# A change to a kernel

A Trainium2 kernel in Tile. Each change is traced through the code before it is run; then its result is given, and at the end why.

## The inputs

From the reference program:

~~~python
D_MODEL = 2048
BATCH = 1
SEQ = 256
DEPTH = 2
GRID_W = 64
HEAD_DIM = 128
N_MIX_HEADS = 12
N_KV_HEADS = 4
N_MEM_HEADS = 4
N_MEM = 256
NA_WIN_H = 8
NA_WIN_W = 16
Q_BLOCK = 128
D_FF = 4 * D_MODEL
ROPE_THETA = 10000.0
EPS = 1e-6
N_MIXERS = 2
N_A_LAYERS = (DEPTH + 1) // N_MIXERS
N_B_LAYERS = DEPTH // N_MIXERS
MIX_WIDTH = N_MIX_HEADS * HEAD_DIM
KV_WIDTH = N_KV_HEADS * HEAD_DIM
MEM_WIDTH = N_MEM_HEADS * HEAD_DIM
A_IN_WIDTH = 3 * MIX_WIDTH + MEM_WIDTH
B_IN_WIDTH = MIX_WIDTH + 2 * KV_WIDTH + MEM_WIDTH
CAT_WIDTH = MIX_WIDTH + MEM_WIDTH
kernel_name = "hybrid_natten_axialgqa_encoder"
_drawn_inputs = setup_inputs
def setup_inputs(seed: int = 0) -> dict:
    key = jax.random.key(seed)
    ks = jax.random.split(key, 16)
    f32 = jnp.float32
    def dense(k, shape, fan_in):
        return jax.random.normal(k, shape, f32) * (fan_in ** -0.5)
    def gain(k, shape):
        return 1.0 + 0.02 * jax.random.normal(k, shape, f32)
    return {
        "x": jax.random.normal(ks[0], (BATCH, SEQ, D_MODEL), f32),
        "mem": jax.random.normal(ks[1], (BATCH, N_MEM, D_MODEL), f32),
        "mem_norm": gain(ks[2], (D_MODEL,)),
        "attn_norm": gain(ks[3], (DEPTH, D_MODEL)),
        "mlp_norm": gain(ks[4], (DEPTH, D_MODEL)),
        "a_w_in": dense(ks[5], (N_A_LAYERS, D_MODEL, A_IN_WIDTH), D_MODEL),
        "a_rpb": 0.1 * jax.random.normal(ks[6], (N_A_LAYERS, N_MIX_HEADS, 2 * NA_WIN_H - 1, 2 * NA_WIN_W - 1), f32),
        "b_w_in": dense(ks[7], (N_B_LAYERS, D_MODEL, B_IN_WIDTH), D_MODEL),
        "b_q_norm": gain(ks[8], (N_B_LAYERS, HEAD_DIM)),
        "b_k_norm": gain(ks[9], (N_B_LAYERS, HEAD_DIM)),
        "w_mem_kv": dense(ks[10], (DEPTH, D_MODEL, 2 * MEM_WIDTH), D_MODEL),
        "w_o": dense(ks[11], (DEPTH, CAT_WIDTH, D_MODEL), CAT_WIDTH),
        "w_up": dense(ks[12], (DEPTH, D_MODEL, D_FF), D_MODEL),
        "w_down": dense(ks[13], (DEPTH, D_FF, D_MODEL), D_FF),
        "final_norm": gain(ks[14], (D_MODEL,)),
    }
def setup_inputs(seed=0):
    import zlib
    import numpy as np
    out = dict(_drawn_inputs(seed))
    spreads = {}
    factors = {'mem_norm': 8.0,
     'attn_norm': 7.34,
     'a_rpb': 3.061,
     'b_q_norm': 8.0,
     'b_k_norm': 8.0,
     'final_norm': 2.789}
    for name, (base, spread) in spreads.items():
        noise = np.random.default_rng([zlib.crc32(name.encode()), seed]).standard_normal(out[name].shape)
        drawn = base * np.exp(spread * noise) if base else spread * noise
        out[name] = __import__('jax').numpy.asarray(drawn.astype(out[name].dtype))
    for name, factor in factors.items():
        out[name] = (out[name] * factor).astype(out[name].dtype)
    return out
~~~

## The kernel

This version passes the check below. Parts that the changes do not touch are left out, as marked.

~~~python
import math
from contextlib import ExitStack
import numpy as np
import concourse.bass as bass
import concourse.tile as tile
from concourse import mybir
from concourse._compat import with_exitstack
F32 = mybir.dt.float32
F32R = mybir.dt.float32r
BF16 = mybir.dt.bfloat16
AF = mybir.ActivationFunctionType
ALU = mybir.AluOpType
AX = mybir.AxisListType
P = 128
D = 2048
SEQ = 256
NT = SEQ // P
KT = D // P
DFF = 8192
HD = 128
NH = 12
NKV = 4
NMH = 4
GRID_W = 64
WIN_H, WIN_W = 8, 16
ROWS = SEQ // GRID_W
THETA = 10000.0
EPS = 1e-6
SCALE = HD**-0.5
CH = 2048
HALF = CH // 2
FIRST_CHUNKS = 3
PARTS = 8
# ... lines 34 to 39 stand in the diff
C_COS = 0
C_SIN = C_COS + NT * HD
C_QN = C_SIN + NT * HD
C_KN = C_QN + HD
C_END = C_KN + HD
XW = KT * SEQ
G_MEM, G_A0, G_A1, G_M0, G_M1 = range(5)
BJ = ROWS + 2
class Work:
    def __init__(self, kind, src, acts, first, begins, last, start, done):
# ... lines 50 to 55 stand in the diff
        self.run, self.after, self.stages, self.ahead = run, after, (load, pre, prep), ahead
@with_exitstack
def encoder_kernel(ctx: ExitStack, tc: tile.TileContext, t: dict, out: bass.AP):
    nc = tc.nc
    pools = {}
    def opened(name, side="left", space=None, bufs=1):
        kw = {"space": space} if space else {}
        manager = tc.tile_pool(name=name, bufs=bufs, side=side, reuse_waits="tile", **kw)
        pools[name] = manager, manager.__enter__()
# ... lines 65 to 68 left out
    const = opened("const")
    keep = opened("keep")
    small = opened("small", bufs=3)
    dram = opened("dram", space=bass.MemoryType.DRAM)
    class at:
        pass
    def open_sums():
        at.acc = opened("ps_acc", space=bass.MemoryType.PSUM, bufs=4)
        at.att = opened("ps_att", space=bass.MemoryType.PSUM, bufs=4)
# ... lines 78 to 88 stand in the diff
    mem0 = h.rearrange("p a b -> p (a b)")
    raws = [at.ring.tile([P, CH], F32, tag="raw", bufs=4, name=f"raw{c}") for c in range(FIRST_CHUNKS)]
    for j in range(8):
        s = slice(j * 512, (j + 1) * 512)
        nc.sync.dma_start(mem0[:, s], t["memT"][:, s])
        if j % 2 == 0:
            s = slice(j * 256, (j + 2) * 256)
            for c in range(FIRST_CHUNKS):
                nc.sync.dma_start(raws[c][:, s], t["w_km0"][c][:, s])
# ... lines 98 to 104 left out
    def gain(which, k):
        return gains[:, which * KT + k : which * KT + k + 1]
    box: dict = {}
    plan: list = []
    state = {"tick": 0}
    pending: list = []
    order: list[Grain] = []
    def halves_of(w):
# ... lines 113 to 124 stand in the diff
            if hf == 0:
                w.start(w)
            hi, lo = tiles.pop(hf)
            if w.kind == "S":
                s_products(w, hf * (KT // 2), KT // 2, hi, lo)
            else:
                for i in range(NT):
                    m_products(w, w.first + 2 * hf, 2, i, hi, lo, w.begins and hf == 0, w.last and hf == 1)
        def after():
            if w.last:
                w.done(w)
            if w.early == "last":
                to_work()
# ... lines 138 to 143 stand in the diff
        s = slice(STILL_AT // 4, STILL_AT // 4 + HALF) if kind == "S" else slice(0, HALF)
        return tuple(at.ring.tile([P, HALF + 64], F32R, tag=n, bufs=4, name=n)[:, s] for n in ("hi", "lo"))
    pin = tc.keep_in_program_order
    def later(n, fn, *args):
        pending.append((state["tick"] + n, fn, args))
    def tick():
        state["tick"] += 1
        while True:
# ... lines 152 to 156 left out
    def m_products(w, k0, nk, i, hi, lo, begins, ends, keep_order=False):
        acts = w.acts
        for j in range(nk):
# ... lines 160 to 162 left out
            first = nc.tensor.matmul(w.ps[i], ah, hi[:, s], start=st, stop=False)
            if keep_order:
                pin(first)
            nc.tensor.matmul(w.ps[i], ah, lo[:, s], start=False, stop=False)
            nc.tensor.matmul(w.ps[i], al, hi[:, s], start=False, stop=sp)
    def s_products(w, k0, nk, hi, lo):
        acts, ps = w.acts(), w.ps[:, :SEQ]
        for j in range(nk):
# ... lines 171 to 173 left out
            nc.tensor.matmul(ps, hi[:, s], acts[:, k, :SEQ], start=n == 0, stop=False)
            nc.tensor.matmul(ps, hi[:, s], acts[:, k, SEQ:], start=False, stop=False)
            nc.tensor.matmul(ps, lo[:, s], acts[:, k, :SEQ], start=False, stop=n == KT - 1)
    def begin():
        box["memT"] = at.cat.tile([P, KT, 512], F32R, tag="cat", name="memT")
        tiles = {}
        for w in plan[:FIRST_CHUNKS]:
            w.start(w)
        for q in range(4):
            for k in range(4 * q, 4 * q + 4):
                split_pair(box["memT"], mem0[:, k * SEQ : (k + 1) * SEQ], G_MEM, k)
                if k % 4 == 0:
                    for c, w in enumerate(plan[:FIRST_CHUNKS]):
                        if q % 2 == 0:
                            tiles[c] = new_half("S")
                        s = slice(q % 2 * 512, q % 2 * 512 + 512)
                        split(*(x[:, s] for x in tiles[c]), raws[c][:, q * 512 : (q + 1) * 512])
            for c, w in enumerate(plan[:FIRST_CHUNKS]):
                s = slice(q % 2 * 512, q % 2 * 512 + 512)
                s_products(w, 4 * q, 4, *(x[:, s] for x in tiles[c]))
        for w in plan[:FIRST_CHUNKS]:
            w.done(w)
    def run_all():
        begin()
        for w in plan[FIRST_CHUNKS:]:
            order.extend([w] if isinstance(w, Grain) else halves_of(w))
        reached = [0, 0, 0]
        def ahead(n):
            for stage in range(3):
                while reached[stage] < len(order) and reached[stage] < n + order[reached[stage]].ahead[stage]:
# ... lines 204 to 207 left out
        for i in range(4):
            tick()
            ahead(min(i - 2, 0))
        for n, g in enumerate(order):
            ahead(n)
            g.run()
            if g.after:
                g.after()
            tick()
    def add_s(src, acts, done):
        def start(w):
            w.ps = at.acc.tile([P, 512], F32, tag="acc", name="ps_s")
        plan.append(Work("S", src, acts, 0, True, True, start, done))
# ... lines 221 to 224 left out
    def add_ms(blocks, acts, order, banks=None):
        ps = {}
        for n, (b, c) in enumerate(order):
# ... lines 228 to 234 left out
            plan.append(Work("M", blocks[b][0][c], acts, c * 4, begins, last, start, blocks[b][1]))
    def split(dst_hi, dst_lo, src):
        first = nc.scalar.activation(dst_hi, src, AF.Copy)
        return first, nc.vector.tensor_tensor(dst_lo, src, dst_hi.bitcast(F32), op=ALU.subtract)
    def rstd_of(ss, n, name):
        w = ss.shape[-1]
        v = small.tile([P, w], F32, tag="rs_v", name=f"{name}_v")
        nc.vector.tensor_scalar(v, ss, 1.0 / n, EPS, op0=ALU.mult, op1=ALU.add)
# ... lines 243 to 245 left out
    def transposed(dst, src, ks, which):
        for a in range(0, len(ks), 2):
            pt = at.att.tile([P, 2, SEQ], F32, tag="att", name="pt_n")
            for b, k in enumerate(ks[a : a + 2]):
                for i in range(NT):
                    nc.tensor.transpose(pt[:, b, i * P : (i + 1) * P], src(i, k), ident)
            for b, k in enumerate(ks[a : a + 2]):
                last = split_pair(dst, pt[:, b, :], which, k)
        return last
    def split_pair(dst, src, which, k):
        g = gain(which, k)
        first = nc.scalar.activation(dst[:, k, :SEQ], src, AF.Copy, scale=g)
# ... lines 258 to 264 stand in the diff
        nc.tensor.matmul(pt[:, :SEQ], ones, dg.rearrange("p a b -> p (a b)"), start=True, stop=True)
        nc.vector.tensor_copy(res, pt[:, :SEQ])
    def summed(ps, name, row, factor=1.0):
# ... lines 268 to 273 stand in the diff
            i = NT - 1 - s
            qh, ql = qT[:, i * P : (i + 1) * P], qT[:, SEQ + i * P : SEQ + (i + 1) * P]
# ... lines 276 to 282 stand in the diff
            over = bass.AP(tensor=bias.tensor, offset=bias.offset,
                           ap=[bias.ap[0], [2 * GRID_W, NT], [1, SEQ]])
            nc.vector.tensor_tensor(sc, sc_ps, over, op=ALU.add)
        src = sc_ps if bias is None else sc
        nc.vector.tensor_reduce(nm, src, axis=AX.X, op=ALU.max, negate=True)
        for s in range(NT):
            nc.scalar.activation(sc[:, s, :], src[:, s, :], AF.Exp, bias=nm[:, s : s + 1],
                                 accum_out=sm[:, s : s + 1])
        rs = small.tile([P, NT], F32, tag="rs", name="rs")
        nc.vector.reciprocal(rs, sm)
        for s in range(NT):
            if factor is None:
                nc.vector.tensor_scalar(sc[:, s, :], sc[:, s, :], rs[:, s : s + 1], None, op0=ALU.mult)
            else:
                i = NT - 1 - s
# ... lines 298 to 303 stand in the diff
            i = NT - 1 - s
            for k in range(NT):
                nc.tensor.transpose(pt[:, k, i * P : (i + 1) * P], sc[:, s, k * P : (k + 1) * P], ident)
# ... lines 307 to 335 stand in the diff
        return lambda: box[name]
    def wide(name, at=0):
        room = keep.tile([P, KT * 512 + P], F32R, tag="wide", name=name)
        return room[:, at // 4 : at // 4 + KT * 512].rearrange("p (a b) -> p a b", b=512)
    def keys(name):
        return at.work.tile([P, NMH, 512], F32R, tag="keys", bufs=1, name=name)
    def values(tag, name, bufs=None):
        return at.work.tile([P, 2, NT, 512], F32R, tag=tag, bufs=bufs, name=name)
    def head_of(v, hd):
        return lambda part, kt: v[:, part, kt, hd * HD : (hd + 1) * HD]
    def put_value(dst, ps, r):
        nc.scalar.activation(dst[:, 0], ps, AF.Copy, scale=r)
        nc.vector.scalar_tensor_tensor(dst[:, 1], ps, r, dst[:, 0].bitcast(F32), op0=ALU.mult, op1=ALU.subtract)
# ... lines 349 to 351 left out
    mem_k = dram.tile([P, NMH, 512], F32, name="mem_k")
    mem_v = dram.tile([P, NT, 2, 512], F32, name="mem_v")
    def km_done(layer, hd):
        def f(w):
            if layer == 0:
                later((12, 12, 13, 8)[hd], put, w)
            else:
                put(w)
        def put(w):
            s = summed(w.ps, "km", box["mem_row"])
            if layer == 0:
                if hd == 0:
                    box["km"] = keys("km")
                split(box["km"][:, hd, :SEQ], box["km"][:, hd, SEQ:], s)
            else:
                k = at.work.tile([P, 512], F32R, tag="b_y2", name="km_w")
                split(k[:, :SEQ], k[:, SEQ:], s)
                nc.sync.dma_start(mem_k[:, hd, :], k.bitcast(F32))
        return f
    def vm_done(layer):
        def f(w):
            if layer == 0:
# ... lines 374 to 376 left out
            for i in range(NT):
                v = at.work.tile([P, 2, 512], F32R, tag="pT", name="vm_w")
# ... lines 379 to 387 left out
    def add_mem(layer):
        for hd in range(NMH):
            add_s(t[f"w_km{layer}"][hd], get("memT"), km_done(layer, hd))
        add_m([t[f"w_vm{layer}"][c] for c in range(4)], parts_of("memT"), vm_done(layer), layer == 0)
    mem_sq = at.work.tile([P, 512], F32, tag="b_o", bufs=3, name="mem_sq")
    def mem_squares(j):
# ... lines 394 to 396 left out
        else:
            y = at.work.tile([P, 512], F32, tag="b_y", name="mem_y")
            pin(nc.scalar.activation(y, m, AF.Square))
            nc.vector.tensor_tensor(mem_sq, mem_sq, y, op=ALU.add)
    def mem_stats():
# ... lines 402 to 406 left out
        box["mem_col"] = keep.tile([P, NT], F32, name="mem_col")
        nc.vector.tensor_copy(box["mem_col"], rstd_of(pt[:, :NT], D, "mem"))
        box["mem_row"] = at.work.tile([P, SEQ], F32, tag="mem_row", bufs=1, name="mem_row")
        along_free(box["mem_col"], box["mem_row"])
    def x_load():
        for i in range(NT):
            pin(nc.sync.dma_start(h[:, i, :], t["x"][i * P : (i + 1) * P, :]))
        box["xT"] = []
        for a in range(2):
            y = at.work.tile([P, 8, SEQ], F32, tag="l4", name="xT")
            pin(nc.sync.dma_start(y.rearrange("p a b -> p (a b)"), t["xT"][:, a * XW // 2 : (a + 1) * XW // 2]))
            box["xT"].append(y)
    def x_stats():
        ss = small.tile([P, NT], F32, tag="ss0", name="x_ss")
        for i in range(NT):
            for b in range(4):
                sq = at.work.tile([P, 512], F32, tag="b_y2", name="sq")
                nc.scalar.activation(sq, h[:, i, b * 512 : (b + 1) * 512], AF.Square, accum_out=ssq[0][:, i, b : b + 1])
        nc.vector.tensor_reduce(ss, ssq[0], axis=AX.X, op=ALU.add)
        box["x_col"] = keep.tile([P, NT], F32, name="x_col")
        box["x_mean"] = keep.tile([P, NT], F32, name="x_mean")
        nc.vector.tensor_scalar(box["x_mean"], ss, 1.0 / D, EPS, op0=ALU.mult, op1=ALU.add)
# ... lines 429 to 435 stand in the diff
            box["nT"] = wide("nT0", 480)
        for k in (2 * j, 2 * j + 1):
            split_pair(box["nT"], box["xT"][k // 8][:, k % 8, :], G_A0, k)
    add_mem(0)
    add_mem(1)
    GH = 4
    def a_v_done(g):
        def f(w):
            box["v", g] = values("l4", "va")
            put_values(box["v", g], w.ps, box["x_col"])
        return f
    def a_q_done(hd):
        def f(w):
            q = at.work.tile([P, 512], F32R, tag="b_y", name="qT")
            s = summed(w.ps, "q", box["x_row"], SCALE)
            split(q[:, :SEQ], q[:, SEQ:], s)
            box["q", hd] = q
        return f
    def a_k_done(hd):
        def f(w):
            k = at.work.tile([P, 512], F32R, tag="b_y2", name="kT")
            s = summed(w.ps, "k", box["x_row"])
            split(k[:, :SEQ], k[:, SEQ:], s)
# ... lines 459 to 465 stand in the diff
            if hd == 0:
                box["cat"] = at.cat.tile([P, KT, 512], F32R, tag="cat", name="cat0")
            q = at.work.tile([P, 512], F32R, tag="b_y", name="qmT")
            s = summed(w.ps, "qm", box["x_row"], SCALE)
            split(q[:, :SEQ], q[:, SEQ:], s)
            attention([(q, box["km"][:, hd, :], None, head_of(box["vm"], hd), NH + hd, box["cat"])], 1,
                      factor=box["x_col"])
        return f
    for hd in range(NMH):
        add_s(t["w_aqm"][hd], get("nT"), a_qm_done(hd))
    for g in range(NH // GH):
        add_m([t["w_av"][g * 4 + c] for c in range(4)], parts_of("nT"), a_v_done(g))
        for hd in range(g * GH, (g + 1) * GH):
            add_s(t["w_aq"][hd], get("nT"), a_q_done(hd))
            add_s(t["w_ak"][hd], get("nT"), a_k_done(hd))
    def sum_squares(which, i, nb):
        sq = at.side.tile([P, 512], BF16, tag="junk", bufs=1, name="sq")
        nc.scalar.activation(sq, h[:, i, nb * 512 : (nb + 1) * 512], AF.Square,
                             accum_out=ssq[which][:, i, nb : nb + 1])
    def mean_square(which, n, name):
        s = small.tile([P, NT], F32, tag="ss0", name="ss_t")
        nc.vector.tensor_reduce(s, ssq[which][:, :, :n], axis=AX.X, op=ALU.add)
        v = keep.tile([P, NT], F32, tag=name, name=name)
        nc.vector.tensor_scalar(v, s, 1.0 / (n * 512), EPS, op0=ALU.mult, op1=ALU.add)
# ... lines 490 to 494 left out
    def o_done(layer, nb):
        which = 2 * layer
        def guard():
            box["near"] = mean_square(which, GUARD, "near")
            box["scale"] = keep.tile([P, NT], F32, tag="scale", name="scale")
            nc.gpsimd.tensor_tensor(box["scale"], box["near"], mhalf[:, :NT], op=ALU.pow)
            box["hT"] = wide(f"hT{layer}")
        def begun():
            y = at.side.tile([P, NT, 512], F32, tag="T", bufs=2, name="h_s")
# ... lines 504 to 506 left out
        def scaled(b):
            y = at.side.tile([P, NT, 512], F32, tag="T", bufs=2, name="h_s")
# ... lines 509 to 511 left out
            transposed(box["hT"], lambda i, k: y[:, i, k % 4 * P : (k % 4 + 1) * P],
                       list(range(b * 4, b * 4 + 4)), (G_M0, G_M1)[layer])
        def inv():
            v = mean_square(which, 4, "full")
            box["inv"] = keep.tile([P, NT], F32, tag="inv", name="inv")
            nc.vector.reciprocal(v, v)
            nc.vector.tensor_tensor(box["inv"], v, box["near"], op=ALU.mult)
            box["ninv"] = keep.tile([P, NT], F32, tag="ninv", name="ninv")
            nc.vector.tensor_scalar(box["ninv"], box["inv"], -1.0, None, op0=ALU.mult)
        def f(w):
            if nb == 0:
                closed("work")
                at.side = opened("side", side="right")
            def add():
                for i in range(NT):
                    hs = h[:, i, nb * 512 : (nb + 1) * 512]
                    nc.vector.tensor_tensor(hs, w.ps[i], hs, op=ALU.add)
            def squares():
                for i in range(NT):
                    sum_squares(which, i, nb)
            if nb < 3:
                add()
                squares()
            if nb == GUARD - 1:
                later(1, guard)
                for b in range(GUARD):
                    later(2 + 2 * b, scaled, b)
                later(7, begun)
            if nb == 3:
                y = box["begun"]
                for i in range(NT):
                    nc.vector.scalar_tensor_tensor(y[:, i, :], w.ps[i], box["scale"][:, i : i + 1], y[:, i, :],
                                                   op0=ALU.mult, op1=ALU.add)
                box["ready"] = transposed(box["hT"], lambda i, k: y[:, i, k % 4 * P : (k % 4 + 1) * P],
                                          list(range(12, KT)), (G_M0, G_M1)[layer])
                later(4, past, add)
                later(6, past, squares)
                later(8, past, inv)
        return f
    def add_o_still(layer):
        heads = [*range(NH, KT), *range(NH)]
        works = []
        for n in range(KT):
            def start(w):
                w.ps = at.acc.tile([P, 512], F32, tag="acc", name="ps_s")
# ... lines 557 to 587 stand in the diff
            v = mean_square(2 * layer, 4, "full")
            box["inv"] = keep.tile([P, NT], F32, tag="inv", name="inv")
            nc.vector.reciprocal(v, v)
            nc.vector.tensor_tensor(box["inv"], v, box["x_mean"], op=ALU.mult)
# ... lines 592 to 601 stand in the diff
                closed("work")
# ... lines 603 to 618 stand in the diff
            if n:
                order = [(b, c) for b in range(2) for c in range(4)]
            else:
                order = [(b, c) for b in range(2) for c in (first, second)]
                order += [(b, c) for c in (third, late) for b in range(2)]
            add_ms([([t[f"w_o{layer}"][nb * 4 + c] for c in range(4)], o_done(layer, nb)) for nb in (n, n + 1)],
                   parts_of("cat"), order)
    FIRST = ("p3", 6, 0), ("p1", 0, 1), ("p2", 2, 2)
    SECOND = ("p5", 3, 0), ("p7", 4, 1), ("p6", 5, 2), ("p4", 1, 3)
    def u_products(ps, k0, nk, hi, lo):
        acts = box["hT"]
        for j in range(nk):
            k = k0 + j
            s = slice(j * P, (j + 1) * P)
            nc.tensor.matmul(ps, hi[:, s], acts[:, k, :SEQ], start=k == 0, stop=False)
            nc.tensor.matmul(ps, hi[:, s], acts[:, k, SEQ:], start=False, stop=False)
            nc.tensor.matmul(ps, lo[:, s], acts[:, k, :SEQ], start=False, stop=k == KT - 1)
    def half_of_side(raw, hf, place=0):
        s = slice(place // 4, place // 4 + HALF)
        tiles = tuple(at.side.tile([P, HALF + 64], F32R, tag=n, bufs=2, name=n)[:, s] for n in ("uh", "ul"))
        box.setdefault("splits", []).append(split(*tiles, raw[:, hf * HALF : (hf + 1) * HALF]))
        return tiles
    def loaded(src, tag):
        raw = at.side.tile([P, CH], F32, tag=tag, bufs=2, name=f"raw_{tag}")
        nc.sync.dma_start(raw, src)
        return raw
    def up_grains(layer, part, m):
        own = {}
        def load():
            own["raw"] = loaded(t[f"w_up{layer}"][part * PK + m], "U")
        def prep(hf):
            own[hf] = half_of_side(own["raw"], hf)
        def run(hf):
            if hf == 0:
                if part == 0:
                    own["ps"] = at.acc.tile([P, 512], F32, tag="acc", name="ps_u")[:, :SEQ]
                else:
                    if part == 1 and m == 0:
                        closed("ps_att", "ps_acc")
                        at.sums = opened("ps_sums", space=bass.MemoryType.PSUM)
                        box["ps"] = {}
                    own["ps"] = at.sums.tile([P, 512], F32, tag="up", name="ps_u")[:, :SEQ]
            u_products(own["ps"], hf * (KT // 2), KT // 2, *own.pop(hf))
        def after():
            if part == 0 and m == 0:
                closed("cat", "ring")
# ... lines 665 to 667 left out
            squared(layer, part, m, own["ps"])
        return [Grain(lambda: run(0), None, load, None, lambda: prep(0), SOON),
                Grain(lambda: run(1), after, None, None, lambda: prep(1), SOON)]
    def squared(layer, part, m, ps):
        e = m % 2
        if e == 0:
            box["c"] = at.mlp.tile([P, 8, P], F32, tag="c", bufs=2, name="c")
# ... lines 675 to 680 left out
        if part == PARTS - 1:
            a = at.mlp.tile([P, 2, 4, P], F32R, tag="a", bufs=6, name="a_p")
            split(a[:, 0], a[:, 1], c[:, :4])
        else:
            for d, x, y, op in ((4, 2, 0, ALU.subtract), (5, 1, 0, ALU.add), (6, 5, 2, ALU.subtract),
                                (7, 3, 6, ALU.subtract)):
                nc.vector.tensor_tensor(c[:, d, :], c[:, x, :], c[:, y, :], op=op)
            a = at.mlp.tile([P, 2, 7, P], F32R, tag="a", bufs=6, name="a_s")
            split(a[:, 0], a[:, 1], c[:, 1:])
        box["a", part, m // 2] = a
        if part == PARTS - 1 and m == PK - 1 and layer == 1:
            later(2, load_gf)
    def down_grains(layer, part, n, begins, ends):
        q, j = part % 2 ^ n // STEPS, n % STEPS
        own = {}
        def load():
            src = t[f"w_pair{layer}"][(part * 2 + q) * STEPS + j]
            own["b"] = at.side.tile([P, 3 * 512], F32, tag="b", bufs=2, name="b")
            nc.sync.dma_start(own["b"], src[:, : 3 * 512])
            own["t"] = at.side.tile([P, 4, 512], F32, tag="T", bufs=2, name="t")
            nc.sync.dma_start(own["t"][:, 0, :], src[:, 3 * 512 :])
# ... lines 702 to 705 left out
        def pre():
            s = own["t"]
            nc.vector.tensor_tensor(s[:, 1, :], s[:, 0, :], block(0), op=ALU.add)
            nc.gpsimd.dma_start(s[:, 0, :], block(1), accum_op=ALU.add)
        def prep_first():
            own["first"] = tuple(at.mlp.tile([P, 3 * 512], F32R, tag=x, name=x) for x in ("bh", "bl"))
            split(*own["first"], own["b"])
        def prep_second():
            s = own["t"]
            nc.vector.tensor_tensor(s[:, 2, :], s[:, 1, :], block(1), op=ALU.add)
            nc.vector.tensor_tensor(s[:, 3, :], s[:, 2, :], block(2), op=ALU.add)
            own["second"] = tuple(at.mlp.tile([P, CH], F32R, tag=x, name=x) for x in ("th", "tl"))
            split(*own["second"], s.rearrange("p a b -> p (a b)"))
        def run(which, products):
            hi, lo = own.pop(which)
            a = box["a", part, j]
            for name, ai, bi in products:
                if begins:
                    box["ps"][name] = at.sums.tile([P, 512], F32, tag=name, name=name)
                ps, s = box["ps"][name], slice(bi * 512, (bi + 1) * 512)
                nc.tensor.matmul(ps, a[:, 0, ai, :], hi[:, s], start=begins, stop=False)
                nc.tensor.matmul(ps, a[:, 0, ai, :], lo[:, s], start=False, stop=False)
                nc.tensor.matmul(ps, a[:, 1, ai, :], hi[:, s], start=False, stop=ends)
        def after(products):
# ... lines 730 to 732 left out
        def after_second():
            after(SECOND)
            if ends:
                box["z_set"].add(q)
            if ends and (part, n) in FOLDS:
                folded(q)
        return [Grain(lambda: run("first", FIRST), lambda: after(FIRST), load, behind(pre), behind(prep_first), SOON),
                Grain(lambda: run("second", SECOND), after_second, None, None, behind(prep_second), SOON)]
    def columns_of(i, q, b):
        return h[:, i, q * 1024 + b * 512 : q * 1024 + (b + 1) * 512]
    def add_scaled(hs, src, factor):
        nc.vector.scalar_tensor_tensor(hs, src, factor, hs, op0=ALU.mult, op1=ALU.add)
    def taken(q, name):
        ps, inv = box["ps"][name], box["inv"]
# ... lines 747 to 751 left out
        if q in box["z_set"]:
            nc.vector.tensor_tensor(z, ps, z, op=ALU.add)
# ... lines 754 to 768 left out
    def plain_grains(layer, nb):
# ... lines 770 to 775 left out
        def prep(c, hf):
            if c == 0:
                own[c, hf] = half_of_side(own[0], hf, MOVING_AT)
            else:
                own[c, hf] = tuple(at.mlp.tile([P, HALF], F32R, tag="bt"[hf] + x, name=f"{x}_p") for x in "hl")
                split(*own[c, hf], own[1][:, hf * HALF : (hf + 1) * HALF])
# ... lines 782 to 787 left out
        def run(n):
            if last:
                return
            c, hf, k0, nk = PIECES[n]
            if n == 0:
                begin()
            for i in range(NT):
                m_products(w, k0, nk, i, *own[c, hf], n == 0, n == 3)
        def after():
# ... lines 797 to 812 left out
    def add_mlp(layer):
        for m in range(PK):
            plan.extend(up_grains(layer, 0, m))
        for x, (p, n) in enumerate(STEPS_OF):
            begins = x == 0 or HALF_OF[x - 1] != HALF_OF[x]
            ends = x == len(STEPS_OF) - 1 or HALF_OF[x + 1] != HALF_OF[x]
            up, down = up_grains(layer, p + 1, n), down_grains(layer, p, n, begins, ends)
            plan.extend((up[0], down[0], up[1], down[1]))
        for nb in range(4):
            plan.extend(plain_grains(layer, nb))
    def load_gf():
        box["gf"] = keep.tile([P, D], F32, tag="wide", name="gf")
        nc.sync.dma_start(box["gf"], bass.AP(tensor=t["gf"].tensor, offset=t["gf"].offset, ap=[[0, P], [1, D]]))
    def times_gf(nb):
        s = slice(nb * 512, (nb + 1) * 512)
        for i in range(NT):
            nc.vector.tensor_tensor(h[:, i, s], h[:, i, s], box["gf"][:, s], op=ALU.mult)
    def down_done(layer, nb):
        def f(w):
            for i in range(NT):
                add_scaled(h[:, i, nb * 512 : (nb + 1) * 512], w.ps[i], box["inv"][:, i : i + 1])
            for i in range(NT):
                sum_squares(2 * layer + 1, i, nb)
            if layer == 1:
                later(1, times_gf, nb)
# ... lines 838 to 840 left out
            later(1, transposed, box["nT"], lambda i, k: h[:, i, k * P : (k + 1) * P],
                  list(range(nb * 4, nb * 4 + 4)), G_A1)
            if nb == 3:
                closed("mlp")
                open_ring()
                def norm():
                    box["rstd"] = keep.tile([P, NT], F32, name="rstd1")
                    v = mean_square(1, 4, "full")
                    nc.gpsimd.tensor_tensor(box["rstd"], v, mhalf[:, :NT], op=ALU.pow)
                later(2, norm)
        return f
    def finish(w, i):
        last = slice(D - 512, D)
        hs = h[:, i, last]
        nc.vector.scalar_tensor_tensor(hs, w.ps[i], box["inv"][:, i : i + 1], hs, op0=ALU.mult, op1=ALU.add)
        sum_squares(3, i, 3)
        s = small.tile([P, 1], F32, tag="ss0", name="ss_f")
        nc.vector.tensor_reduce(s, ssq[3][:, i, :], axis=AX.X, op=ALU.add)
        r = rstd_of(s, D, "fin")
        nc.vector.scalar_tensor_tensor(hs, hs, r, box["gf"][:, last], op0=ALU.mult, op1=ALU.mult)
        for a in range(3):
            p = h[:, i, a * 512 : (a + 1) * 512]
            if a == 2:
                nc.vector.tensor_scalar(p, p, r, None, op0=ALU.mult)
# ... lines 865 to 871 left out
    def rope_tables(name, c, factor=1.0):
        cst = box["cst"]
        g = cst[:, c : c + HD]
        cg = at.work.tile([P, NT, HD], F32, tag="cos", bufs=1, name=f"cos_{name}")
        sg = at.work.tile([P, NT, HD], F32, tag="sin", bufs=1, name=f"sin_{name}")
        gs = g.rearrange("p (a b c) -> p a b c", a=2, b=2)
        for i in range(NT):
            pin(nc.vector.scalar_tensor_tensor(cg[:, i, :], cst[:, C_COS + i * HD : C_COS + (i + 1) * HD], factor, g,
                                               op0=ALU.mult, op1=ALU.mult))
            s = cst[:, C_SIN + i * HD : C_SIN + (i + 1) * HD].rearrange("p (a b c) -> p a b c", a=2, b=2)
            d = sg[:, i, :].rearrange("p (a b c) -> p a b c", a=2, b=2)
            for b in range(2):
                pin(nc.vector.scalar_tensor_tensor(d[:, :, b, :], s[:, :, b, :], factor, gs[:, :, 1 - b, :],
                                                   op0=ALU.mult, op1=ALU.mult))
        box["rope"] = (cg, sg)
    def rope_load():
        box["cst"] = at.work.tile([P, C_END], F32, tag="l4", name="cst")
        pin(nc.sync.dma_start(box["cst"], t["cst"]))
        later(4, rope_tables, "k", C_KN)
    def heads_T(src, nh, dst):
        for a in range(0, nh, 2):
            pt = at.att.tile([P, 2, SEQ], F32, tag="att", name="pt_h")
            for b in range(2):
                for i in range(NT):
                    nc.tensor.transpose(pt[:, b, i * P : (i + 1) * P],
                                        src[i][:, (a + b) * HD : (a + b + 1) * HD], ident)
            split(dst[:, a : a + 2, :SEQ], dst[:, a : a + 2, SEQ:], pt)
    def normed_heads(w):
        cg, sg = box["rope"]
        outs = []
        for i in range(NT):
            y2 = at.work.tile([P, 4, HD], F32, tag="b_y2", name="b_y2")
# ... lines 904 to 908 left out
            nc.gpsimd.tensor_scalar(r, r, box["rstd"][:, i : i + 1], None, op0=ALU.mult)
            y = at.work.tile([P, 4, HD], F32, tag="b_y", name="b_y")
            for j in range(4):
                nc.scalar.activation(y[:, j, :], w.ps[i][:, j * HD : (j + 1) * HD], AF.Copy, scale=r[:, j : j + 1])
            o = at.work.tile([P, 4, HD], F32, tag="b_o", bufs=3, name="b_o")
            nc.vector.tensor_tensor(o, y, cg[:, i, None, :].to_broadcast([P, 4, HD]), op=ALU.mult)
# ... lines 915 to 917 left out
            for a in range(2):
                for b in range(2):
                    nc.vector.tensor_tensor(y2v[:, :, a, b, :], yv[:, :, a, 1 - b, :],
                                            sv[:, None, a, b, :].to_broadcast([P, 4, 32]), op=ALU.mult)
            nc.vector.tensor_tensor(o, o, y2, op=ALU.add)
            outs.append(o.rearrange("p a b -> p (a b)"))
        return outs
    def b_k_done(w):
        outs = normed_heads(w)
        box["kT"] = keys("kT1")
        later(1, heads_T, outs, NKV, box["kT"])
        later(3, rope_tables, "q", C_QN, SCALE)
# ... lines 930 to 932 left out
    def b_q_done(blk):
        def f(w):
            outs = normed_heads(w)
            qT = at.work.tile([P, 4, 512], F32R, tag="l4", name="qT1")
            later(1, heads_T, outs, 4, qT)
            kvs = [(blk * 4 + j) // (NH // NKV) for j in range(4)]
            attention([(qT[:, j, :], box["kT"][:, kv, :], None, head_of(box["vb"], kv), blk * 4 + j, box["cat"])
                       for j, kv in enumerate(kvs)], 1, 2, 3)
        return f
    def b_qm_done(w):
        outs = []
        rs = small.tile([P, NT], F32, tag="mx", name="qm_s")
        nc.vector.tensor_scalar(rs, box["rstd"], SCALE, None, op0=ALU.mult)
        for i in range(NT):
            y = at.work.tile([P, 4, HD], F32, tag="b_y", name="b_ym").rearrange("p a b -> p (a b)")
            nc.scalar.activation(y, w.ps[i], AF.Copy, scale=rs[:, i : i + 1])
            outs.append(y)
        qT = at.work.tile([P, 4, 512], F32R, tag="l4", name="qmT1")
        box["cat"] = at.cat.tile([P, KT, 512], F32R, tag="cat", name="cat1")
        later(1, heads_T, outs, NMH, qT)
        attention([(qT[:, j, :], box["km"][:, j, :], None, head_of(box["vm"], j), NH + j, box["cat"])
                   for j in range(NMH)], 1, 0, 0)
    def blocks(nb):
# ... lines 956 to 962 stand in the diff
           [(0, 0), (0, 1), (0, 2), (1, 0), (0, 3), (1, 1), (1, 2), (1, 3)])
    for w in plan[-8:-5]:
        w.early = True
    plan[-6].early = "last"
    add_m(blocks(4), parts_of("nT"), b_v_done)
    for blk in range(3):
        add_m(blocks(blk), parts_of("nT"), b_q_done(blk))
    add_o(1)
    add_mlp(1)
    for j in range(8):
        later(3 + j, mem_squares, j)
    later(2, lambda: pin(nc.sync.dma_start(ident, t["ident"])))
    later(11, mem_stats)
    later(21, x_load)
    for j in range(8):
        later(24 + j, x_norm, j)
    later(26, x_stats)
# ... lines 980 to 982 left out
def s_chunks(w):
    n = w.shape[1] // P
    return np.ascontiguousarray(w.reshape(KT, P, n, P).transpose(2, 1, 0, 3)).reshape(n, P, CH)
def m_chunks(w):
    k, n = w.shape
    x = w.reshape(k // D, 4, 4, P, n // 512, 512).transpose(0, 4, 1, 3, 2, 5)
    return np.ascontiguousarray(x).reshape(-1, P, CH)
def pair_chunks(w):
    p = w.shape[0] // (2 * STEPS * P)
    x = w.reshape(p, STEPS, 2, P, 2, 2, 512).transpose(0, 4, 1, 3, 2, 5, 6)
    x = x.reshape(p, 2, STEPS, P, 4, 512)[:, :, :, :, [3, 0, 2, 1]]
    return np.ascontiguousarray(x).reshape(-1, P, CH)
def plain_chunks(w):
    x = w.reshape(2, 4, P, 4, 512).transpose(3, 0, 2, 1, 4)
    return np.ascontiguousarray(x).reshape(-1, P, CH)
# ... lines 998 to 1001 left out
def expanded_bias(rpb):
    nh = rpb.shape[0]
# ... lines 1004 to 1007 left out
    res = np.full((nh, 2, GRID_W, BJ, GRID_W), MASKED, np.float32)
    for r in range(2):
        for j in range(BJ):
            dr = j + ROWS + 1 - r
            res[:, r, :, j, :] = np.where(inside[None], rpb[:, dr][:, dc], np.float32(MASKED))
    return res.reshape(nh, P, BJ * GRID_W)
# ... lines 1014 to 1022 left out
def kernel(**inputs):
# ... lines 1024 to 1027 left out
    mix, memw = NH * HD, NMH * HD
# ... lines 1029 to 1036 left out
    arrays = {
        "x": np.ascontiguousarray(a["x"][0]),
        "xT": by_feature(a["x"][0]),
# ... lines 1040 to 1051 left out
    for i in range(2):
        arrays[f"w_km{i}"] = s_chunks(a["w_mem_kv"][i][:, :memw])
        arrays[f"w_vm{i}"] = m_chunks(a["w_mem_kv"][i][:, memw:])
        if i == 0:
            rows = a["w_o"][i].reshape(KT, HD, D)
            arrays["w_os"] = s_chunks(np.concatenate([rows[NH:], rows[:NH]]).reshape(D, D))
# ... lines 1058 to 1064 left out
    t = {
        n: nc.dram_tensor(f"in_{n}", v.shape, mybir.dt.from_np(v.dtype), kind="ExternalInput").ap()
# ... lines 1067 to 1073 left out
~~~

## The check

Each version is built for the chip and then run in the instruction-level simulator with its race detector on. The run must end, and the outputs must be finite and agree with the reference within bounds. A version can fail by a data race, a semaphore race, a deadlock, NaN or inf, wrong values, a read of memory that it has not written, or a refusal by the build. The simulator fills memory that was never written with NaN and refuses most reads of bytes that still belong to an earlier tile. Tile gives a tile its slot at its first write; tiles of one tag take their slots in the order in which the code first writes them, while other ready work may be reordered; a deadlock over slots is found when the kernel is built.

## Change 1, to the kernel above

~~~diff
--- before.py
+++ after.py
@@ -34,6 +34,7 @@
 PK = DFF // PARTS // P
 STEPS = PK // 2
 GUARD = 3
+ROW_PAD = 112
 MOVING_AT = 160
 STILL_AT = 64
 MASKED = -1e30
@@ -50,6 +51,7 @@
         self.kind, self.src, self.acts = kind, src, acts
         self.first, self.begins, self.last, self.start, self.done = first, begins, last, start, done
         self.early = False
+        self.ahead = 0
         self.kts = range(KT)
 class Grain:
     def __init__(self, run, after=None, load=None, pre=None, prep=None, ahead=(8, 5, 3)):
@@ -78,11 +80,12 @@
     def open_ring():
         at.ring = opened("ring")
         at.cat = opened("cat")
-    def open_work():
+    def open_work(scores):
         at.work = opened("work", side="right", bufs=2)
+        at.scores = scores
     open_sums()
     open_ring()
-    open_work()
+    open_work(4)
     gains = const.tile([P, 5 * KT], F32, name="gains")
     nc.sync.dma_start(gains, t["gains"])
     h = keep.tile([P, NT, D], F32, name="h")
@@ -113,12 +116,15 @@
         tiles = {}
         def load():
             tiles["raw"] = loaded(w.src, "U")
+        def fetch():
+            tiles["raw"] = at.ring.tile([P, CH], F32, tag="raw", bufs=4, name="raw")
+            nc.sync.dma_start(tiles["raw"], w.src)
         def prep_early(hf):
             tiles[hf] = half_of_side(tiles["raw"], hf, MOVING_AT)
         def prep(hf):
             if hf == 0:
-                tiles["raw"] = at.ring.tile([P, CH], F32, tag="raw", bufs=4, name="raw")
-                nc.sync.dma_start(tiles["raw"], w.src)
+                if not w.ahead:
+                    fetch()
             tiles[hf] = new_half(w.kind)
             split(*tiles[hf], tiles["raw"][:, hf * HALF : (hf + 1) * HALF])
         def run(hf):
@@ -138,6 +144,9 @@
         if w.early:
             return [Grain(lambda: run(0), None, load, None, lambda: prep_early(0), SOON),
                     Grain(lambda: run(1), after, None, None, lambda: prep_early(1), SOON)]
+        if w.ahead:
+            return [Grain(lambda: run(0), None, fetch, None, lambda: prep(0), (w.ahead, 5, 3)),
+                    Grain(lambda: run(1), after, None, None, lambda: prep(1), (w.ahead, 5, 3))]
         return [Grain(lambda: run(0), None, None, None, lambda: prep(0)),
                 Grain(lambda: run(1), after, None, None, lambda: prep(1))]
     def new_half(kind):
@@ -258,7 +267,7 @@
         return first, nc.vector.scalar_tensor_tensor(dst[:, k, SEQ:], src, g, dst[:, k, :SEQ].bitcast(F32),
                                        op0=ALU.mult, op1=ALU.subtract)
     def along_free(r, res):
-        dg = at.work.tile([P, NT, P], F32, tag="sc", bufs=3, name="diag")
+        dg = at.work.tile([P, NT, P], F32, tag="sc", bufs=at.scores, name="diag")
         for i in range(NT):
             nc.vector.tensor_scalar(dg[:, i, :], ident, r[:, i : i + 1], None, op0=ALU.mult)
         pt = at.att.tile([P, 512], F32, tag="att", name="pt_r")
@@ -268,6 +277,15 @@
         s = at.work.tile([P, SEQ], F32, tag="sum_s", name=f"{name}_s")
         nc.vector.scalar_tensor_tensor(s, ps[:, :SEQ], factor, row, op0=ALU.mult, op1=ALU.mult)
         return s
+    def moved(dst, src):
+        f = dst.shape[-1]
+        x = dram.tile([P, 4, f], F32, tag=f"turn{f}", bufs=4, name="turn")
+        to = x.rearrange("(b r) a f -> a r b f", r=32)
+        for a in range(4):
+            nc.sync.dma_start(to[a], src[32 * a : 32 * a + 32])
+        nc.gpsimd.dma_start(dst, x)
+    def scores(name):
+        return at.work.tile([P, NT, SEQ], F32, tag="sc", bufs=at.scores, name=name)
     def attend(qT, kT, bias=None, factor=None):
         sc_ps = at.att.tile([P, NT, SEQ], F32, tag="att", name="sc_ps")
         for s in range(NT):
@@ -276,7 +294,7 @@
             nc.tensor.matmul(sc_ps[:, s, :], qh, kT[:, :SEQ], start=True, stop=False)
             nc.tensor.matmul(sc_ps[:, s, :], qh, kT[:, SEQ:], start=False, stop=False)
             nc.tensor.matmul(sc_ps[:, s, :], ql, kT[:, :SEQ], start=False, stop=True)
-        sc = at.work.tile([P, NT, SEQ], F32, tag="sc", bufs=3, name="sc")
+        sc = scores("sc")
         nm = small.tile([P, NT], F32, tag="nm", name="nm")
         sm = small.tile([P, NT], F32, tag="sm", name="sm")
         if bias is not None:
@@ -298,6 +316,19 @@
                 nc.vector.tensor_scalar(sc[:, s, :], sc[:, s, :], rs[:, s : s + 1], factor[:, i : i + 1],
                                         op0=ALU.mult, op1=ALU.mult)
         return sc
+    def turned(sc):
+        x = scores("sc_t").rearrange("p a b -> p (a b)")
+        nc.vector.transpose(x.rearrange("p (b k s j) -> p s k b j", b=4, k=2, s=2),
+                            sc.rearrange("p s (k b r) -> p s k b r", k=2, b=4))
+        back = sc.rearrange("p a b -> p (a b)").rearrange("p (a f) -> p a f", a=4)
+        moved(back, x.rearrange("p (b f) -> p b f", b=4))
+        return back
+    def attend2_turned(back):
+        pT = at.work.tile([P, 2, NT, SEQ], F32R, tag="pT", name="pT")
+        src = back.rearrange("p a (k f) -> p k a f", k=2)
+        hi, lo = (pT[:, n].rearrange("p k (a f) -> p k a f", a=4) for n in range(2))
+        split(hi, lo, src)
+        return pT
     def attend2(sc):
         pt = at.att.tile([P, NT, SEQ], F32, tag="att", name="pt_a")
         for s in range(NT):
@@ -307,29 +338,38 @@
         pT = at.work.tile([P, 2, NT, SEQ], F32R, tag="pT", name="pT")
         split(pT[:, 0], pT[:, 1], pt)
         return pT
-    def attend3(pT, v, head, cat):
+    def attend3(pT, v, head, cat, blocks=False):
         av = at.att.tile([P, 512], F32, tag="att", name="av")
         for k in range(NT):
             nc.tensor.matmul(av[:, :SEQ], v(0, k), pT[:, 0, k, :], start=k == 0, stop=False)
             nc.tensor.matmul(av[:, :SEQ], v(0, k), pT[:, 1, k, :], start=False, stop=False)
             nc.tensor.matmul(av[:, :SEQ], v(1, k), pT[:, 0, k, :], start=False, stop=k == NT - 1)
+        if blocks:
+            hi, lo = (cat[:, head, n * SEQ : (n + 1) * SEQ].rearrange("p (s a j) -> p s a j", s=2, a=4) for n in range(2))
+            src = av[:, :SEQ].rearrange("p (a s j) -> p s a j", a=4, s=2)
+            for s in range(NT):
+                split(hi[:, NT - 1 - s], lo[:, NT - 1 - s], src[:, s])
+            return
         split(cat[:, head, :SEQ], cat[:, head, SEQ:], av[:, :SEQ])
-    def attention(jobs, at, gap=1, lag=1, factor=None):
+    def attention(jobs, at, gap=1, lag=1, blocks=None, factor=None):
         def step(n, job, prev):
             qT, kT, bias, v, head, cat = job
             if n == 0:
                 res = attend(qT, kT, bias, factor)
+                if blocks:
+                    res = turned(res)
             elif n == 1:
-                res = attend2(prev)
+                res = attend2_turned(prev) if blocks else attend2(prev)
             else:
-                return attend3(prev, v, head, cat)
+                return attend3(prev, v, head, cat, blocks)
             results[n, head] = res
         results = {}
+        lags = blocks or (0, lag, 2 * lag)
         for t in range(len(jobs) + 2):
             for n in range(3):
                 if 0 <= t - n < len(jobs):
                     j = t - n
-                    later(at + gap * j + lag * n,
+                    later(at + gap * j + lags[n],
                           lambda n=n, job=jobs[j]: step(n, job, results.get((n - 1, job[4]))))
     ssq = [keep.tile([P, NT, 4], F32, name=f"ssq{i}") for i in range(4)]
     def get(name):
@@ -429,7 +469,7 @@
         nc.gpsimd.tensor_tensor(box["x_col"], box["x_mean"], mhalf[:, :NT], op=ALU.pow)
         box["x_root"] = keep.tile([P, NT], F32, name="x_root")
         nc.vector.tensor_tensor(box["x_root"], box["x_mean"], box["x_col"], op=ALU.mult)
-        box["x_row"] = keep.tile([P, SEQ], F32, name="x_row")
+        box["x_row"] = keep.tile([P, SEQ + ROW_PAD], F32, name="x_row")[:, :SEQ]
         along_free(box["x_col"], box["x_row"])
     def x_norm(j):
         if j == 0:
@@ -459,7 +499,7 @@
             b = at.work.tile([P, BJ * GRID_W], F32, tag="b_o", bufs=3, name="bias")
             nc.sync.dma_start(b, t["bias"][hd])
             attention([(box.pop(("q", hd)), k, b, head_of(box["v", hd // GH], hd % GH), hd, box["cat"])], 1,
-                      factor=box["x_col"])
+                      blocks=(0, 4, 5) if hd < NH - 1 else None, factor=box["x_col"])
         return f
     def a_qm_done(hd):
         def f(w):
@@ -557,31 +597,30 @@
             works.append(Work("S", t["w_os"][n], get("cat"), 0, True, True, start, o_still_done(layer, n)))
             works[-1].kts = heads
         first = [halves_of(w) for w in works[:4]]
+        for w in works[4:7]:
+            w.ahead = 5
         for hf in range(2):
             plan.extend(x[hf] for x in first)
         plan.extend(works[4:])
     def o_still_done(layer, n):
+        pair, quad = n // 2, n // 4
         def back():
             room = box["room"]
-            x, y, z = (room[:, i, :] for i in range(3))
+            x, y = (room[:, pair % 2 * 2 + i, :] for i in range(2))
             nc.vector.transpose(y.rearrange("p (b i d r) -> p d i b r", b=4, i=2, d=2),
                                 x.rearrange("p (d i b j) -> p d i b j", d=2, i=2, b=4))
-            f = P
-            turn = dram.tile([P, 4, f], F32, tag="turn", bufs=4, name="turn")
-            to = turn.rearrange("(b r) a f -> a r b f", r=32)
-            for a in range(4):
-                nc.sync.dma_start(to[a], y.rearrange("p (b f) -> p b f", b=4)[32 * a : 32 * a + 32])
+            z = box["x_s", quad][:, 4:, :].rearrange("p a b -> p (a b)") if pair % 2 == 0 else room[:, 0, :]
             z = z.rearrange("p (a f) -> p a f", a=4)
-            nc.gpsimd.dma_start(z, turn)
-            later(5, landed, z, n // 2)
-        def landed(z, pair):
+            moved(z, y.rearrange("p (b f) -> p b f", b=4))
+            later(LANDED, landed, z)
+        def landed(z):
             src = z.rearrange("p a (i d r) -> p i d a r", i=2, d=2)
             for i in range(NT):
                 dst = h[:, i, pair * 256 : (pair + 1) * 256].rearrange("p (d a r) -> p d a r", d=2, a=4)
                 nc.scalar.activation(dst, src[:, i], AF.Copy, scale=box["x_root"][:, i : i + 1])
             if pair % 2:
                 for i in range(NT):
-                    sum_squares(2 * layer, i, pair // 2)
+                    sum_squares(2 * layer, i, quad)
             if pair == KT // 2 - 1:
                 inv()
         def inv():
@@ -592,10 +631,9 @@
             box["ninv"] = keep.tile([P, NT], F32, tag="ninv", name="ninv")
             nc.vector.tensor_scalar(box["ninv"], box["inv"], -1.0, None, op0=ALU.mult)
         def rows(q):
-            x = at.side.tile([P, 3 * 512], F32, tag="b", bufs=2, name="x_s")[:, : 4 * SEQ]
-            nc.sync.dma_start(x, t["xT"][:, q * 4 * SEQ : (q + 1) * 4 * SEQ])
-            x = x.rearrange("p (a b) -> p a b", b=SEQ)
-            nc.vector.tensor_tensor(x, x, box["x_row"][:, None, :].to_broadcast([P, 4, SEQ]), op=ALU.mult)
+            x = at.side.tile([P, 3 * 512], F32, tag="b", bufs=2, name="x_s").rearrange("p (a b) -> p a b", b=SEQ)
+            nc.sync.dma_start(x[:, :4], t["xT"][:, q * 4 * SEQ : (q + 1) * 4 * SEQ].rearrange("p (a b) -> p a b", b=SEQ))
+            nc.vector.tensor_tensor(x[:, :4], x[:, :4], box["x_row"][:, None, :].to_broadcast([P, 4, SEQ]), op=ALU.mult)
             box["x_s", q] = x
         def f(w):
             if n == 0:
@@ -603,16 +641,17 @@
                 at.side = opened("side", side="right")
                 box["hT"] = wide(f"hT{layer}")
                 rows(0)
-            if n % 4 == 0 and n < 12:
-                rows(n // 4 + 1)
-            if n % 2 == 0:
+            if n % 4 == 2 and n < 12:
+                rows(quad + 1)
+            if n % 4 == 0:
                 box["room"] = at.side.tile([P, 4, 512], F32, tag="T", bufs=2, name="room")
-            x = box["room"][:, 0, n % 2 * SEQ : n % 2 * SEQ + SEQ]
-            nc.vector.tensor_tensor(x, w.ps[:, :SEQ], box["x_s", n // 4][:, n % 4, :], op=ALU.add)
+            x = box["room"][:, pair % 2 * 2, n % 2 * SEQ : n % 2 * SEQ + SEQ]
+            nc.vector.tensor_tensor(x, w.ps[:, :SEQ], box["x_s", quad][:, n % 4, :], op=ALU.add)
             split_pair(box["hT"], x, (G_M0, G_M1)[layer], n)
             if n % 2:
                 back()
         return f
+    LANDED = 8
     def add_o(layer):
         first, second, third, late = 3, 0, 1, 2
         for n in (0, 2):
@@ -956,7 +995,7 @@
         return [t["w_b"][nb * 4 + c] for c in range(4)]
     def to_work():
         closed("side")
-        open_work()
+        open_work(3)
         mem_back()
         later(1, rope_load)
     add_ms([(blocks(5), b_qm_done), (blocks(3), b_k_done)], parts_of("nT"),
~~~

### Trace

1. The diff, in order.
 - Constants: `ROW_PAD = 112`; `Work` gains `ahead = 0`.
 - `open_work(scores)` stores `at.scores`: 4 at first, 3 from `to_work`.
 - `halves_of`: a new `fetch` (ring tag "raw", 4 slots) and a branch for `w.ahead`.
 - `along_free`: tag "sc" takes `bufs=at.scores`.
 - New `moved` (DRAM tag "turn128"), `scores`, `turned`, `attend2_turned`; `attend` takes its tile from `scores`.
 - `attend3` gains `blocks`, with a new output split from PSUM `av` into `cat`.
 - `attention` gains `blocks`, used as lags.
 - `x_row` widens by 448 B.
 - `a_k_done` passes `blocks=(0, 4, 5)` for `hd < 11`.
 - `add_o_still`: `ahead = 5` for works 4 to 6.
 - `o_still_done`: room holds two pairs, z moves into `x_s` or room row 0, and `LANDED = 8`.

2. `open_work`: is `at.scores` set before its first read? `open_work(4)` runs in the body before any `along_free` or `scores` call, and `to_work` calls `open_work(3)`. Both precede use. The "sc" slot is P x 512 fp32, 2048 B, so growth is 2 KiB per partition plus 448 B for `x_row`. The full SBUF total cannot be formed from the printed lines.

3. `fetch` and `prep`: does `tiles["raw"]` exist when `prep(0)` splits it? For `w.ahead` works the first Grain's `load` is `fetch`, with lead 5 against prep's 3, and `ahead(n)` serves stage 0 before stage 2. Without `ahead`, `prep(0)` calls `fetch` itself. One raw write per work either way.

4. `moved` from `turned`: `x` is [128, 512], viewed `"p (b f)"` with b=4, so f=128 and `src` is [128, 4, 128]. `to[a]` is [32, 4, 128] and `src[32a:32a+32]` is [32, 4, 128]. The DRAM tile gets row `b*32+r`, column block `a`. All 128 x 4 x 128 elements are written by a = 0..3 before `nc.gpsimd.dma_start(dst, x)` reads them; Tile tracks that dependency on a pool tile. Shapes agree.

5. `turned`'s transpose: input `"p s (k b r) -> p s k b r"` is [128, 2, 2, 4, 32]. Output `"p (b k s j) -> p s k b j"` is [128, 2, 2, 4, 32]. The Trainium skill says VectorE's transpose works on 32x32 blocks. Element (query 32a+j, s, key k*128+b*32+r) goes to partition 32a+r at (b, k, s, j). After `moved`, `back` at partition 32b+r holds (a, k, s, j). So partition is the key within tile k, and the query order is (a, s, j) per k. Both operands are SBUF at partition 0. `back` overwrites `sc`, whose last read is this transpose, a tracked write after read.

6. `attend2_turned`: `src` `"p a (k f) -> p k a f"` with k=2 is [128, 2, 4, 64]. `pT[:, n]` viewed `"p k (a f) -> p k a f"` is [128, 2, 4, 64]. Equal shapes; each `pT` row of 256 columns is ordered (a, s, j), where f = (s, j) = 2 x 32.

7. `attend3` with `blocks`: `av[:, :SEQ]` columns inherit (a, s, j). The destination is `"p (s a j) -> p s a j", s=2, a=4`, shape [128, 2, 4, 32], so `hi[:, NT - 1 - s]` is [128, 4, 32]. The source line is `src = av[:, :SEQ].rearrange("p (a s j) -> p a s j", a=4, s=2)`, shape [128, 4, 2, 32]. Question: does `src[:, s]` select the s half? Dimension 1 of the result is `a`, because the output pattern keeps the order `p a s j`. So `src[:, 0]` is block a=0, shape [128, 2, 32], 64 elements per partition, and `src[:, 1]` is block a=1. For contrast, `landed` uses `"p a (i d r) -> p i d a r"`, which moves the selected axis in front.

8. Follow the operands. `split` calls `nc.scalar.activation(dst_hi, src, AF.Copy)` with 128 output and 64 input elements per partition. Then comes `tensor_tensor(dst_lo, src, dst_hi.bitcast(F32))` with in0 [128, 2, 32], in1 [128, 4, 32] and out [128, 4, 32]. For s=0 and s=1 alike the middle axes are 2 and 4. No size-1 axis could be read as a broadcast, and no `to_broadcast` is present. An elementwise instruction cannot pair 64 inputs with 128 outputs.

9. Is the path reached? `a_k_done(0)` passes `(0, 4, 5)`, since 0 < 11. In `attention`, n=2 calls `attend3(prev, v, head, cat, blocks)`, a non-empty tuple, so `if blocks:` is taken. `later` runs the step while the program is being traced, so the mismatched instruction is formed during the build. Heads 0 to 10 all take it. Were it let through, half of the queries (a = 2 and 3) would never reach `cat`, and the values would be wrong.

10. `o_still_done`: does a new "b" or "T" tile come before the last read of the one it replaces? Call the tick at n=1's completion X; then n=2 is X+1, n=3 X+2, n=4 X+4, n=5 X+6, n=6 X+8. `landed` for pair 0 is due at X+8, before n=6's own done, where `rows(2)` takes the first "b" slot. Pair 1 lands at X+10, and the third room is taken at n=8, X+12. Pair 2 lands at X+14 and `rows(3)` comes at X+16. These close in order, the first with no spare tick. `x_s[:, 4:, :]` is [128, 2, 256], 512 elements, so z views correctly. Room row 0 as z for odd pairs is written after even-pair reads, which are tracked.

11. Weighing. Transpose, DRAM round trip and slot timing hold as printed. The split in `attend3` has unequal operand shapes on every schedule, met while tracing the first natten head, before anything runs. The forecast is a refusal by the build; wrong values come second, if the builder did not compare operand shapes.

Verdict before the run: the build refuses it (chance of passing: 4 in 100).

### Result

The version passed the check. It also gave the right result on a Trainium2 chip.

## Why change 1 passed

A near version read memory that it had not written, or went out of bounds:

~~~text
RuntimeError: Attempt to read data for sbuf tensor cat0_1142 (id: 153) accessed memory that's potentially conflicting with
  - memT_121 (line 187, id: 20)
~~~

From that version to this one:

~~~diff
--- before.py
+++ after.py
@@ -500,5 +500,5 @@
             nc.sync.dma_start(b, t["bias"][hd])
             attention([(box.pop(("q", hd)), k, b, head_of(box["v", hd // GH], hd % GH), hd, box["cat"])], 1,
-                      blocks=(0, 4, 5), factor=box["x_col"])
+                      blocks=(0, 4, 5) if hd < NH - 1 else None, factor=box["x_col"])
         return f
     def a_qm_done(hd):
~~~

The riskiest place is the last natten head. `attention` is called with `at` = 1, so with `blocks=(0, 4, 5)` `attend3` falls 6 ticks after the `k` work's done. Let that done come at grain G: the write into `cat` head 11 is then traced just before grain G+6.

In `add_o_still`, `plan.extend(x[hf] for x in first)` puts four first halves at G+1 to G+4 and the first second half at G+5. `heads = [*range(NH, KT), *range(NH)]` ends in head 11, so a second half covers heads 4 to 11. G+5 would read head 11 one grain before its write is traced, and Tile can only order a read after a write already traced.

`if hd < NH - 1 else None` gives head 11 the lags 0, 1, 2: `attend3` is due 3 ticks after the done and is traced just before G+3. Head 10 ends at G-4, so its late write comes before G+2.

The near version drops that condition. Its message says a read of `cat0` met bytes of `memT`, the earlier tile of tag "cat" in a pool of one slot. The message does not name the head; head 11 is likely, as only its lags differ. The rule comes from the check and the code's order.

The trace in hindsight. Step 7 decided the forecast and is false: it took `src[:, s]` as one block `a` of shape [128, 2, 32]. The columns of `av` run (a, s, j), and `split` needs the four blocks of one `s`, [128, 4, 32]. Right values in the simulator and on the chip rule out the step's reading, and a line with output `p a s j` cannot be what ran. Steps 8, 9 and 11 inherit the error; the refusal, and the wrong values named as second, are both absent from the passing version.

No step asked why step 1's `hd < 11` exception is there. Counting `blocks[2]` plus `at` against the four first halves in `add_o_still` would have shown the real risk and what closes it. Step 10 made this kind of count, but only for the "b" and "T" tiles; its numbers hold.

To carry over. When a change delays a step that writes part of a tile, count its ticks for the last producer against the first grain that reads that part, since a read traced before its write is not ordered after it.
